# A change to a kernel

A Trainium2 kernel in Tile. Each change is traced through the code before it is run; then its result is given, and at the end why.

## The inputs

From the reference program:

~~~python
D_MODEL = 1024
BATCH = 1
SEQ = 512
DEPTH = 1
GRID_W = 64
CTX_LEN = 256
GLA_HEADS = 4
GLA_DK = 64
GLA_DV = 128
GLA_KEY = GLA_HEADS * GLA_DK
GLA_VAL = GLA_HEADS * GLA_DV
GLA_RANK = 16
GLA_CHUNK = 64
GATE_NORMALIZER = 16.0
POOL_WINDOWS = (2, 4, 8, 16)
POOL_GROUPS = 4
POOL_CH = 128
POOL_WIDTH = POOL_GROUPS * POOL_CH
N_BRANCHES = 2
N_EXPERTS = 16
D_EXPERT = 1024
EC_CAPACITY = 2
EPS = 1e-6
CTX_COLS = (GLA_KEY, GLA_VAL, GLA_RANK, GLA_RANK)
N_CTX_COLS = GLA_KEY + GLA_VAL + 2 * GLA_RANK
ALL_COLS = (N_CTX_COLS, GLA_KEY, GLA_VAL, POOL_WIDTH, N_BRANCHES * D_MODEL)
D_IN = N_CTX_COLS + GLA_KEY + GLA_VAL + POOL_WIDTH + N_BRANCHES * D_MODEL
DEPTH_2 = 2
HEAD_DIM = 64
ROPE_THETA = 10000.0
NORM_EPS = 1e-6
QUERY_BLOCK = 128
N_MEM = 256
SWA_HEADS = 8
SWA_KV_HEADS = 2
SWA_WINDOW = 128
NSA_HEADS = 8
NSA_KV_GROUPS = 2
NSA_CMP_BLOCK = 32
NSA_CMP_STRIDE = 16
NSA_SEL_BLOCK = 64
NSA_N_SEL = 16
NSA_WINDOW = 512
NSA_FORCE_BONUS = 1e4
MLA_HEADS = 8
N_BRANCH = 3
def setup_inputs(seed=0):
    out = dict(first_inputs(seed))
    for name, value in second_inputs(seed + 1).items():
        if name != "x":
            out[name + "_2"] = value
    return out
def setup_inputs(seed=0):
    import zlib
    import numpy as np
    out = dict(_drawn_inputs(seed))
    spreads = {}
    factors = {'ctx': 2.72,
     'c_ctx': 3.761,
     'norm1_g': 6.382,
     'norm2_g': 7.023,
     'b_decay': 6.935,
     'gla_norm_g': 8.0,
     'swa_sinks_2': 5.187,
     'nsa_pe_k_2': 8.0,
     'nsa_pe_v_2': 2.712,
     'mla_q_norm_2': 4.65,
     'mla_kv_norm_2': 2.802,
     'norm_xattn_2': 3.425}
    for name, (base, spread) in spreads.items():
        noise = np.random.default_rng([zlib.crc32(name.encode()), seed]).standard_normal(out[name].shape)
        drawn = base * np.exp(spread * noise) if base else spread * noise
        out[name] = jnp.asarray(drawn.astype(out[name].dtype))
    for name, factor in factors.items():
        out[name] = (out[name] * factor).astype(out[name].dtype)
    return out
~~~

## The kernel

This version passes the check below. Parts that the changes do not touch are left out, as marked.

~~~python
from contextlib import ExitStack
import concourse.bass as bass
import concourse.tile as tile
from concourse import mybir
F32 = mybir.dt.float32
F32R = mybir.dt.float32r
I32 = mybir.dt.int32
U8 = mybir.dt.uint8
AF = mybir.ActivationFunctionType
ALU = mybir.AluOpType
AX = mybir.AxisListType.X
P = 128
T = 512
NT = 4
CT = 256
D = 1024
ND = 8
EPS = 1e-6
NEG = -1e30
class Kern:
    def __init__(self, tc, a, out):
        self.tc, self.nc, self.a, self.out = tc, tc.nc, a, out
    NG, NF, NP = 10, 3, 8
    def bank(self, tag, bufs):
        return self.psum.tile([P, 512], F32, tag=tag, name=tag, bufs=bufs)
    def hi_lo(self, src, hi, lo, scale=None):
        nc = self.nc
        if scale is None:
            nc.scalar.copy(hi, src)
            nc.vector.tensor_tensor(lo, src, hi.bitcast(F32), op=ALU.subtract)
        else:
            nc.scalar.activation(hi, src, AF.Copy, scale=scale)
# ... lines 33 to 42 stand in the diff
    def piece(self, src, q, t=None):
        if t is None:
            t = self.ring.tile([P, 2, D], F32, tag="pc", name="pc", bufs=self.NP)
        self.nc.sync.dma_start(t, src[q * 256:(q + 1) * 256, :].rearrange("(k p) c -> p k c", p=P))
# ... lines 47 to 58 stand in the diff
        hi, lo = self.wtiles(nk, C)
        self.hi_lo(raw, hi, lo)
        return hi, lo
    def mm3(self, ps, w, x, ks, start=True, stop=True):
# ... lines 63 to 68 left out
    def proj_T(self, ps, w, c, M, x, n0, N, nk, start=True, stop=True, k0=0):
        self.mm3(
            ps,
            tuple((lambda k, t=t: t[:, k, c:c + M]) for t in w),
            tuple((lambda k, t=t: t[:, k, n0:n0 + N]) for t in x),
            [(k, k0 + k) for k in range(nk)], start, stop,
        )
    def proj_tok(self, ps, w, c, C, x, n0, nk, start=True, stop=True, k0=0):
        nc = self.nc
        for k in range(nk):
            xh, xl = (t[:, k0 + k, n0:n0 + P] for t in x)
            wh, wl = (t[:, k, c:c + C] for t in w)
            nc.tensor.matmul(ps, xh, wh, start=start and k == 0, stop=False)
            nc.tensor.matmul(ps, xh, wl, start=False, stop=False)
            nc.tensor.matmul(ps, xl, wh, start=False, stop=stop and k == nk - 1)
    def sq_acc(self, acc, src, first, N):
        nc = self.nc
        if first:
            nc.scalar.activation(acc, src, AF.Square)
            return
        sq = self.sp.tile([P, 512], F32, tag="tm", name="sq", bufs=5)
        nc.scalar.activation(sq[:, :N], src, AF.Square)
        nc.vector.tensor_tensor(acc, acc, sq[:, :N], op=ALU.add)
    def rsqrt(self, v, nt):
        nc = self.nc
        y, w = (self.sp.tile([P, 8], F32, tag="rs", name="rs", bufs=6)[:, :nt] for _ in range(2))
        nc.vector.tensor_scalar(y.bitcast(I32), v.bitcast(I32), 1, None, op0=ALU.logical_shift_right)
        nc.vector.tensor_scalar(y.bitcast(I32), y.bitcast(I32), -1.0, 1597463007.0, op0=ALU.mult, op1=ALU.add)
        for _ in range(3):
# ... lines 98 to 103 left out
        ps = self.bank(self.pst, 2)
# ... lines 105 to 111 left out
        ps = self.bank(self.pst, 2)
# ... lines 113 to 115 left out
    def rstd(self, acc, n, N, dst):
        self.spread(self.inv_rms(acc, n, N // P), N, dst)
    def load_rms(self, src, nt, dst, queue):
        nc, sp = self.nc, self.sp
        tms = []
        s = sp.tile([P, 8], F32, tag="rs", name="rs", bufs=6)[:, :nt]
        for t in range(nt):
            tm = self.cp.tile([P, D], F32, tag=f"tm{nt}", name="tm", bufs=nt)
            queue.dma_start(tm, src[t * P:(t + 1) * P, :])
            sq = self.cp.tile([P, D], F32, tag="tm2", name="sq", bufs=2) if nt == 4 else self.cp.tile([P, D], F32, tag="tm4", name="sq", bufs=4)
            nc.scalar.activation(sq, tm, AF.Square, accum_out=s[:, t:t + 1])
            tms.append(tm)
        nc.vector.tensor_scalar(s, s, 1.0 / D, EPS, op0=ALU.mult, op1=ALU.add)
# ... lines 129 to 134 left out
        for k in range(ND):
            ps = self.bank("t", 2)
            for t in range(nt):
                nc.tensor.transpose(ps[:, t * P:(t + 1) * P], tms[t][:, k * P:(k + 1) * P], self.ident)
            (nc.scalar.copy if k % 2 else nc.vector.tensor_copy)(dst[:, k], ps[:, :nt * P])
    def columns(self, name, parts, pool=None, queue=None):
        nc = self.nc
        n = sum(v.shape[0] // P for v in parts)
        rows = self.tmp("rows")[:, :P]
        cols = (pool or self.cst).tile([P, n], F32, name=name)
        r, offs = 0, []
        for v in parts:
            m = v.shape[0] // P
            (queue or nc.gpsimd).dma_start(rows[r:r + m, :], v.rearrange("(k p) -> k p", p=P))
            offs.append(r)
            r += m
        ps = self.bank(*(("pv", 1) if name in ("cols0", "cols1") else (self.pst, 2)))
        nc.tensor.transpose(ps[:, :n], rows[:n, :], self.ident[:n, :n])
        nc.vector.tensor_copy(cols, ps[:, :n])
        return cols, offs
    def run(self):
        tc, nc, a = self.tc, self.nc, self.a
# ... lines 157 to 168 stand in the diff
        src = self.a[name]
        t = (pool or self.cst).tile(list(src.shape), dt, name=name)
        self.nc.gpsimd.dma_start(t, src)
        return t
    def block1(self):
        tc, nc, a = self.tc, self.nc, self.a
        with tc.tile_pool(name="wp", bufs=1, reuse_waits="tile") as self.wp, tc.tile_pool(name="b1", bufs=1, reuse_waits="tile") as self.sp, tc.tile_pool(name="dr1", bufs=1, space=bass.MemoryType.DRAM) as self.dram:
            self.wps = [self.wp]
            with tc.tile_pool(name="psA", bufs=1, space=bass.MemoryType.PSUM, reuse_waits="tile") as self.psum:
                names = ["ada_b", "norm1_g", "norm2_g", "final_norm_g", "pool_scale", "gla_norm_g"]
                flat = [a[n] if len(a[n].shape) == 1 else a[n][0] for n in names]
                self.cv, _ = self.columns("cols0", [a["c"][0], a["c_ctx"]], queue=nc.sync)
                cols, off = self.columns("cols1", flat)
                self.c1 = {n: cols[:, o:o + v.shape[0] // P] for n, o, v in zip(names, off, flat)}
# ... lines 183 to 189 stand in the diff
        th = sp.tile([P, 2, ND], F32, name="cth")
        cv = self.cv.rearrange("p (i k) -> p i k", i=2)
        nc.scalar.activation(th, cv, AF.Tanh, scale=0.5)
# ... lines 193 to 195 left out
        self.hi_lo(cc, ch[:, 0], ch[:, 1])
        self.ch = ch.rearrange("p z i k -> p (z i) k")
        self.ada01 = self.cst.tile([P, 2, 16], F32, name="ada01")
    def ada_first(self, n):
        nc, sp = self.nc, self.sp
        w = self.a["ada_w"][0]
        ps = self.bank("s", 2)
        for q in range(4):
            if q % 2:
                raw = self.wraw(w, q * 256, 2, n * 512, 512)
            else:
                raw = self.cp.tile([P, 2, 512], F32, tag="aw", name="aw", bufs=3)
                nc.sync.dma_start(raw, w[q * 256:q * 256 + 256, n * 512:n * 512 + 512].rearrange("(k p) c -> p k c", p=P))
            w2 = ()
            if q % 2:
                w2 = self.wtiles(2, 512)
                self.hi_lo(raw, *w2)
            for i in range(2):
# ... lines 214 to 216 left out
                if not w2:
                    nc.tensor.matmul(ps[:4, :], self.ch[:, :, k].bitcast(F32), raw[:, i, :], start=k == 0, stop=False)
        row = self.cp.tile([4, 512], F32, tag="adarow", name="adarow", bufs=1)
        nc.scalar.copy(row, ps[:4, :])
        ps = self.bank("s", 2)
        for m in range(4):
            nc.tensor.transpose(ps[:, 4 * m:4 * m + 4], row[:, m * P:(m + 1) * P], self.ident[:4, :4])
        t = sp.tile([P, 4, 2, 2], F32, tag="adat", name="adat", bufs=2)
        nc.vector.tensor_copy(t, ps[:, 0:16].rearrange("p (m z i) -> p m z i", z=2, i=2))
        c = slice(4 * n, 4 * n + 4)
# ... lines 227 to 233 left out
    def ada_part(self, n, sp):
# ... lines 235 to 238 left out
        acc = sp.tile([P, 512], F32, tag="adaacc", name="adaacc", bufs=1)
        for q in range(4):
            raw = sp.tile([P, 2, 512], F32, tag="aw", name="aw", bufs=3)
# ... lines 242 to 248 left out
        ps = self.bank("t", 2)
# ... lines 250 to 266 left out
    def mixer1(self):
        tc, nc, a, sp = self.tc, self.nc, self.a, self.sp
        hx = tuple(sp.tile([P, ND, T], F32R, name=f"hx{i}") for i in range(2))
        og = tuple(sp.tile([P, 4, T], F32R, tag=f"og{i}", name="og", bufs=1) for i in range(2))
        W = a["w_in"][0]
# ... lines 272 to 274 left out
        with tc.tile_pool(name="gla0", bufs=1, reuse_waits="tile") as gp:
# ... lines 276 to 284 left out
            with tc.tile_pool(name="b1c", bufs=1, side="right", reuse_waits="tile") as cp:
# ... lines 286 to 337 left out
        self.cstb = self.late.enter_context(tc.tile_pool(name="cstb", bufs=1, side="right", reuse_waits="tile"))
        with tc.tile_pool(name="pm", bufs=1, side="right", reuse_waits="tile") as mo:
            pm = tuple(mo.tile([P, 4, T], F32R, name=f"pm{i}") for i in range(2))
            with tc.tile_pool(name="mo", bufs=1, side="right", reuse_waits="tile") as mo:
                y0 = mo.tile([P, ND, T], F32, name="ya")
                self.fill = [lambda f=f: self.after(f) for f in gates[self.NG:]] + [lambda c=c: self.merge(0, c, og, hx, y0) for c in range(ND)]
                with tc.tile_pool(name="plp", bufs=1, reuse_waits="tile") as pp:
# ... lines 345 to 362 left out
        self.mrp = right(self.mr, "mr")
# ... lines 364 to 366 left out
        return self.sp.tile([P, T], F32, tag="gate", name="gate", bufs=3)
# ... lines 368 to 373 left out
        ps = self.bank("mm", 3)
        self.proj_T(ps, w, 0, P, hx, 0, T, ND)
        g = self.gate_tile()
        nc.scalar.activation(g, ps, AF.Tanh, scale=0.5)
# ... lines 378 to 383 left out
        ps = self.bank("mm", 3)
# ... lines 385 to 389 left out
        nc.vector.scalar_tensor_tensor(t, g, 1.0, ps, op0=ALU.add, op1=ALU.mult)
        nc.gpsimd.tensor_tensor(t, t, y0[:, c], op=ALU.add)
        self.hi_lo(t, y[0][:, c], y[1][:, c], scale=0.5)
    def mixer1_out(self, y, xs, ep, freq, mem):
        nc, a = self.nc, self.a
        E, mp = 16, self.mrp
        wr, wr2 = (mp.tile([P, ND, E], F32, name=n) for n in ("wrt", "wr2"))
        nc.gpsimd.dma_start(wr, a["w_router"][0].rearrange("(k p) e -> p k e", p=P))
        nc.vector.tensor_tensor(wr2, wr, self.a2.unsqueeze(2).to_broadcast([P, ND, E]), op=ALU.mult)
        ps = self.bank("t", 2)
# ... lines 400 to 405 left out
        psr = self.bank("pv", 1)
        acc = self.sp.tile([P, 512], F32, tag="acc", name="acc", bufs=1)
        def rows(j):
# ... lines 409 to 438 left out
        ps = self.bank("t", 2)
# ... lines 440 to 452 left out
        ps = self.bank("t", 2)
# ... lines 454 to 476 left out
    def gla(self, gp, hx, kd, vt, la, og):
        nc, a, sp = self.nc, self.a, self.sp
        W = a["w_in"][0]
# ... lines 480 to 487 left out
        for h in range(4):
# ... lines 489 to 505 left out
            for o, n in ((0, NT), (T, 2)):
# ... lines 507 to 514 left out
                B, E, M = big("B", 2)[:, :N], big("E", 2)[:, :N], big("M", 2)[:, :N]
# ... lines 516 to 522 left out
                if o == 0:
# ... lines 524 to 527 left out
                    E = big("E", 2)[:, :N]
                    nc.scalar.activation(E, M, AF.Exp)
                    nc.vector.tensor_tensor(q2, qd, E, op=ALU.mult)
                    E = big("E", 2)[:, :N]
                    nc.scalar.activation(E, M, AF.Exp, scale=-1.0)
                    nc.vector.tensor_tensor(k3, kd[h][:, 0:T], E, op=ALU.mult)
                    M = big("M", 2)[:, :N]
# ... lines 535 to 538 left out
                E = big("E", 2)[:, :N]
# ... lines 540 to 580 left out
            for d in range(2):
                ps = self.bank("s", 2)
                r = slice(64 * d, 64 * d + 64)
                for t in range(NT):
                    tt = slice(t * P, (t + 1) * P)
# ... lines 586 to 596 left out
            th, sg = big("th"), big("sg", 4)
# ... lines 598 to 600 left out
            for t in range(NT):
                tt = slice(t * P, (t + 1) * P)
# ... lines 603 to 608 left out
            acc = sp.tile([P, 512], F32, tag="tm", name="oacc", bufs=5)
# ... lines 610 to 615 left out
    def pool_branch(self, pp, pm):
        nc, a = self.nc, self.a
        rows, cols = self.const("k_prow", pool=pp), self.const("k_pcol", pool=pp)
# ... lines 619 to 656 left out
    def moe(self):
        tc, nc, a, sp = self.tc, self.nc, self.a, self.sp
        E, CAP = 16, 64
        cst = self.cst
        xT = self.xT
        hh = self.hh
        oh = sp.tile([P, NT, E * CAP], F32R, name="oh")
        slot = sp.tile([P, NT, E], F32, name="slot")
        iota = self.const("k_iota", pool=sp)
        def one_hot(g, t):
            nc.vector.tensor_tensor(
                oh[:, t, g * 256:(g + 1) * 256].rearrange("p (e s) -> p e s", s=CAP),
                iota.unsqueeze(1).to_broadcast([P, 4, CAP]),
                slot[:, t, 4 * g:4 * g + 4].unsqueeze(2).to_broadcast([P, 4, CAP]), op=ALU.is_equal)
# ... lines 671 to 673 left out
        self.hi_lo(self.aff, affs[:, :, 0:E], affs[:, :, 32:48])
        with tc.tile_pool(name="moe0", bufs=1, reuse_waits="tile") as mp, tc.tile_pool(name="psB", bufs=1, space=bass.MemoryType.PSUM, reuse_waits="tile") as self.psum:
# ... lines 676 to 685 left out
            for t in range(NT):
                nc.tensor.transpose(ps[:, t * E:(t + 1) * E], aT[:, t * P:(t + 1) * P], self.ident[:E, :E])
# ... lines 688 to 692 left out
            nc.tensor.matmul(ps[:, 64:128], self.ones, mf, start=True, stop=True)
            tot = mp.tile([P, NT, E], F32, name="tot")
            nc.vector.tensor_copy(tot, ps[:, 64:128].rearrange("p (t e) -> p t e", e=E))
            nc.vector.tensor_scalar(slot, ps[:, 0:64].rearrange("p (t e) -> p t e", e=E), 1.0, None, op0=ALU.add)
            for t in range(1, NT):
                nc.vector.tensor_tensor(slot[:, t:NT], slot[:, t:NT], tot[:, t - 1:t].to_broadcast([P, NT - t, E]), op=ALU.add)
# ... lines 699 to 706 stand in the diff
            fill = []
            lp = ohT = None
            def pump(n=1):
                for f in fill[:n]:
                    f()
                del fill[:n]
            def gather(g):
                t4 = mp.tile([P, 4, ND, CAP], F32, tag="xg", name="xg", bufs=2)
                gc = slice(g * 256, (g + 1) * 256)
# ... lines 716 to 720 left out
                def factors():
# ... lines 722 to 726 left out
                    nc.scalar.copy(r, p[:, :256])
# ... lines 728 to 739 left out
            def slots():
                def turn(p):
                    ps = self.bank("sc", 1)
                    for t in range(NT):
                        nc.tensor.transpose(ps[:, t * P:(t + 1) * P], oh[:, t, p * P:(p + 1) * P].bitcast(F32), self.ident)
                    (nc.scalar.copy if p % 2 else nc.vector.tensor_copy)(ohT[:, p], ps)
                def weights(i):
                    ps = self.bank("sc", 1)
                    for t in range(NT):
                        nc.tensor.matmul(ps[:48, :], affs[:, t, :], oh[:, t, i * 512:(i + 1) * 512], start=t == 0, stop=t == NT - 1)
                    lo = mp.tile([E, 512], F32, tag="half", name="half", bufs=2)
                    nc.scalar.copy(lo, ps[32:48, :])
                    al = mp.tile([E, 512], F32, tag="gs", name="gs", bufs=2)
                    nc.vector.tensor_tensor(al, ps[0:E, :], lo, op=ALU.add)
                    pt = self.bank("sc", 1)
                    for e in range(8):
                        nc.tensor.transpose(pt[:CAP, e * E:(e + 1) * E], al[:, e * CAP:(e + 1) * CAP], self.ident[:E, :E])
                    nc.vector.tensor_copy(wgt[:, 8 * i:8 * i + 8], pt[:CAP, 8 * i:8 * i + 7 * (E + 1) + 1:E + 1])
                return [lambda i=i: weights(i) for i in range(2)] + [lambda p=p: turn(p) for p in range(E // 2)]
            def product(src, x, tag, pre=None):
                pss = [self.bank(tag, 2) for _ in range(2)]
                for q in range(4):
                    w = pre[q] if pre else self.piece(src, q)
                    for k in range(2):
                        c = 2 * q + k
                        for side in range(2):
                            h = (c + side) % 2
                            nc.tensor.matmul(pss[h][64 * side:64 * side + 64, :], x[:, c, :], w[:, k, h * 512:(h + 1) * 512],
                                             start=c < 2, stop=c > 5)
                    if q % 2:
                        pump()
                return pss
            def whole(ps, tag):
                b = mp.tile([CAP, 512], F32, tag="half", name="half", bufs=2)
                nc.scalar.copy(b, ps[64:128, :])
                s = mp.tile([CAP, 512], F32, tag=tag, name=tag, bufs=2)
                nc.vector.tensor_tensor(s, ps[0:64, :], b, op=ALU.add)
                return s
            acts, aTs, ys = {}, {}, {}
            def up(e):
                gps = product(a["w_gate_e"][0, e], xg[e], "g", None if e else self.pre)
                gs = [whole(ps, "gs") for ps in gps]
                for g in gs:
                    th = mp.tile([CAP, 512], F32, tag="half", name="th", bufs=2)
                    nc.scalar.activation(th, g, AF.Tanh, scale=0.5)
                    nc.vector.scalar_tensor_tensor(g, th, 1.0, g, op0=ALU.add, op1=ALU.mult)
                ups = product(a["w_up_e"][0, e], xg[e], "u")
                acts[e] = []
                for g, ps in zip(gs, ups):
                    u = whole(ps, "us")
                    nc.vector.tensor_tensor(u, u, g, op=ALU.mult)
                    acts[e].append(u)
            def turn(e):
                psT = self.bank("x", 1)
                for h, g in enumerate(acts.pop(e)):
                    for i in range(4):
                        f = 4 * h + i
                        nc.tensor.transpose(psT[:, f * CAP:(f + 1) * CAP], g[:, i * P:(i + 1) * P], self.ident[:CAP, :CAP])
# ... lines 798 to 811 stand in the diff
                    nc.vector.tensor_tensor(ys[p][1][r, c], y, ys[p][0][r, c].bitcast(F32), op=ALU.subtract)
            def scatter(ps_):
                def chunk(k):
# ... lines 815 to 818 left out
                            nc.tensor.matmul(ps, ys[p][i][:, k * P:(k + 1) * P], ohT[:, p, :], start=n == 0, stop=n == 2 * len(ps_) - 1)
                            n += 1
                    nc.vector.scalar_tensor_tensor(xT[:, k], ps, self.gt2[:, k:k + 1], xT[:, k], op0=ALU.mult, op1=ALU.add)
# ... lines 822 to 830 stand in the diff
                    if e == 0:
                        self.pres.close()
                        lp = self.pres.enter_context(tc.tile_pool(name="late", bufs=1, side="right", reuse_waits="tile"))
                        ohT = lp.tile([P, E // 2, T], F32R, name="ohT")
                        fill += slots()
                    if e % 4 == 0 and e + 4 < E:
                        fill += gather(e // 4 + 1)
                if e:
                    down(e - 1)
                    if e in (4, 8, 12):
                        fill += scatter([e // 2 - 2, e // 2 - 1])
                    elif e in (14, 16):
                        fill += scatter([e // 2 - 1])
                if e < E:
                    turn(e)
            pump(len(fill))
        self.pres.close()
        self.hhs.close()
    def unit(self, name, dt=F32R):
        return self.sp.tile([P, 512], dt, tag="un", name=name, bufs=self.NU)
    def tmp(self, name, dt=F32):
        return self.sp.tile([P, 512], dt, tag="tm", name=name, bufs=5)
    def block2(self):
# ... lines 854 to 856 left out
        with (
            tc.tile_pool(name="wp2", bufs=1, reuse_waits="tile") as self.wp,
            tc.tile_pool(name="cst2", bufs=1, reuse_waits="tile") as self.cst,
# ... lines 860 to 862 left out
        ):
            self.wps = [self.wp]
            tabs = []
            for i in range(4):
                t = self.cst.tile([P, T], F32, name=f"rope{i}")
# ... lines 868 to 873 left out
    def pump(self, n):
        for f in self.fill[:n]:
            f()
            if self.side:
                self.side.pop(0)()
        self.fill = self.fill[n:]
    def share(self, slots):
        self.pump(-(-len(self.fill) // slots))
    def constants2(self):
        nc, a, cst = self.nc, self.a, self.cstb
        names = ["norm_mix_2", "norm_xattn_2", "norm_mem_2", "norm_ffn_2", "mla_q_norm_2", "mla_kv_norm_2"]
        parts = [a[n][l] for l in range(2) for n in names] + [a["norm_final_2"]]
# ... lines 886 to 907 left out
        self.rot32f = cst.tile([32, 32], F32, name="rot32f")
        nc.gpsimd.dma_start(self.rot32f, a["k_rot"][0:32, P:P + 32])
        self.cmask = self.const("k_cmask", pool=cst)
        self.roped = self.dram0.tile([4, P, T], F32, name="roped")
        return self.const("k_freq", pool=cst)
    def rope_tables(self, sp, freq, i):
# ... lines 914 to 921 left out
        nc.scalar.activation(r, r, AF.Copy, scale=freq[:, i:i + 1])
# ... lines 923 to 930 left out
        nc.scalar.activation(r, r, AF.Sin, scale=0.5)
        nc.scalar.activation(r, r, AF.Square)
        nc.scalar.activation(r, r, AF.Copy, scale=-2.0, bias=1.0)
        nc.sync.dma_start(self.roped[2 * i], r)
    def memory_rows(self):
        nc = self.nc
        self.memd = self.dram0.tile([P, 2, 4, 512], F32, name="memd")
        two = lambda k: self.xT[:, k:k + 2].rearrange("p a c -> p (a c)")
        s = self.sp.tile([P, 8], F32, tag="rs", name="rs", bufs=6)[:, :2]
        for t in range(2):
            nc.sync.dma_start(two(4 + 2 * t), self.a["mem_2"][0, t * P:(t + 1) * P, :])
            nc.scalar.activation(two(2), two(4 + 2 * t), AF.Square, accum_out=s[:, t:t + 1])
        nc.vector.tensor_scalar(s, s, 1.0 / D, EPS, op0=ALU.mult, op1=ALU.add)
        r = self.rsqrt(s, 2)
        for t in range(2):
            nc.scalar.activation(two(4 + 2 * t), two(4 + 2 * t), AF.Copy, scale=r[:, t:t + 1])
        return [two(4 + 2 * t) for t in range(2)]
    def memory(self, tms, i):
# ... lines 949 to 962 stand in the diff
    def norm_start(self, g):
        acc = self.sp.tile([P, 512], F32, tag="acc", name="acc", bufs=1)
        return g, acc, ([], [])
    def norm_add(self, n, k, x, square=True):
        g, acc, h = n
        hi, lo = self.unit("nh"), self.unit("nl")
        self.hi_lo(x, hi, lo, scale=g[:, k:k + 1])
        h[0].append(hi)
        h[1].append(lo)
        if square:
            self.sq_acc(acc, x, k == 0, T)
    def rtile(self):
        return self.sp.tile([P, T], F32, tag="rstd", name="rstd", bufs=2)
    def norm_end(self, n):
        r = self.rtile()
        self.rstd(n[1], D, T, r)
        return n[2], r
    def first_norm(self):
        nc, xT = self.nc, self.xT
        gf = self.c1["final_norm_g"]
# ... lines 983 to 1005 stand in the diff
        nc.vector.scalar_tensor_tensor(v[:, 4:8], v[:, 0:4], EPS, v[:, 4:8], op0=ALU.mult, op1=ALU.add)
        y = self.rsqrt(v, 8)
        r1, r = self.rtile(), self.rtile()
        self.spread(y[:, 4:8], T, r)
        self.spread(y[:, 0:4], T, r1)
        xd = self.dram.tile([ND, P, 512], F32, name="xd0")
        def keep(k):
# ... lines 1013 to 1019 stand in the diff
    def mmT(self, ps, w, c, M, x, ks, start=True, stop=True, w0=0):
        nc = self.nc
        n = len(ks)
        for i, k in enumerate(ks):
            wh, wl = (t[:, w0 + i, c:c + M] for t in w)
            nc.tensor.matmul(ps, wh, x[0][k], start=start and i == 0, stop=False)
            nc.tensor.matmul(ps, wh, x[1][k], start=False, stop=False)
            nc.tensor.matmul(ps, wl, x[0][k], start=False, stop=stop and i == n - 1)
    def block128(self, src, c0, x, nk=ND, tag="mm"):
        w = self.wload(src, 0, nk, c0, P)
        ps = self.bank(tag, 2)
        self.mmT(ps, w, 0, P, x, range(nk))
        return ps
    def scaled(self, ps, r, name="sc"):
        t = self.tmp(name)
        self.nc.vector.tensor_tensor(t, ps, r, op=ALU.mult)
        return t
    def rope(self, ps, i, r=None):
        nc = self.nc
        cos, sin, rot = self.rope_t[i]
        if r is not None:
            ps = self.scaled(ps, r)
        hi, lo = self.sp.tile([P, 512], F32R, tag="qn", name="qn", bufs=4), self.sp.tile([P, 512], F32R, tag="qn", name="qn", bufs=4)
        self.hi_lo(ps, hi, lo)
        pr = self.bank("pt", 2)
        nc.tensor.matmul(pr, rot, hi, start=True, stop=False)
        nc.tensor.matmul(pr, rot, lo, start=False, stop=True)
        t1, t2 = self.tmp("t1"), self.tmp("t2")
        (nc.vector if r is None else nc.gpsimd).tensor_tensor(t1, ps, cos, op=ALU.mult)
        nc.vector.tensor_tensor(t2, pr, sin, op=ALU.mult)
        nc.vector.tensor_tensor(t1, t1, t2, op=ALU.add)
        return t1, hi, lo
    def q_stack(self, q, s, scale):
        nc = self.nc
        st = self.unit("qst")
        r, o = slice(64 * s, 64 * s + 64), slice(64 - 64 * s, 128 - 64 * s)
# ... lines 1056 to 1080 left out
        return self.sp.tile([P, n], F32, tag=name, name=name, bufs=4)
    def ptiles(self):
        return [self.sp.tile([P, n], F32, tag=f"p{i}", name="p", bufs=2) for i, n in enumerate((256, 256, 384, 512))]
    def flip(self, blocks):
# ... lines 1085 to 1089 left out
        hi = self.sp.tile([P, 512], F32R, tag="ph", name="ph", bufs=3)
        lo = self.sp.tile([P, 512], F32R, tag="pl", name="pl", bufs=3)
# ... lines 1092 to 1114 left out
    def causal_values(self, p, v, O, start=True, stop=True):
# ... lines 1116 to 1122 left out
        first = start
        for i, (blocks, uses) in enumerate(groups):
            f = self.flip([blk(*b) for b in blocks])
            for n, (c0, c1, j, o) in enumerate(uses):
                for z in range(2):
                    nc.tensor.matmul(O[:, o:o + c1 - c0], v[j], f[z][:, c0:c1], start=first,
                                     stop=stop and i == 2 and n == 1 and z == 1, skip_group_check=True)
                    first = False
# ... lines 1131 to 1174 left out
    def heads(self, each, out, n=1):
        oc, O, prev = [None], {}, None
        def done(h, i, use, p):
# ... lines 1178 to 1185 left out
            if h % 2:
                hi, lo = self.unit("oh"), self.unit("ol")
# ... lines 1188 to 1198 left out
    def layer(self, l, h, r, xd):
        nc, a, xT, g = self.nc, self.a, self.xT, self.g2[l]
        W = a["w_in_2"][l]
        fill = self.fill
# ... lines 1203 to 1219 left out
        def queries(gr):
            ps = self.bank("o", 2)
            for pp in range(2):
# ... lines 1223 to 1227 left out
                for t in range(NT):
                    o = ps[:, t * P + pp * 64:t * P + pp * 64 + 64]
                    tt = slice(t * P, (t + 1) * P)
# ... lines 1231 to 1251 left out
        def latent(i):
            t = self.scaled(self.block128(W, 2072 + i * P, h), r, "lat")
            nc.sync.dma_start(latd[i], t)
            if i in (0, 3):
                m["acc"] = self.sp.tile([P, 512], F32, tag="acc", name="acc", bufs=1)
# ... lines 1257 to 1260 left out
            t = self.sp.tile([P, 512], F32, tag="gt", name="gl", bufs=3)
# ... lines 1262 to 1264 left out
        def lat_norm():
            for key, i0, n, gl, y in (("ql", 0, 3, g["mla_q_norm_2"], m["ys"][0]), ("kl", 3, 2, g["mla_kv_norm_2"], m["ys"][1])):
# ... lines 1267 to 1269 left out
                for i in range(n):
                    t, hi, lo = self.tmp("lat"), self.unit("lh"), self.unit("ll")
# ... lines 1272 to 1294 left out
                        nc.tensor.transpose(pt[:, t * P:(t + 1) * P], m["pc"][gr][:, t * P:(t + 1) * P], self.ident)
# ... lines 1296 to 1327 left out
        t = self.sp.tile([P, 512], F32, tag="gt", name="gt", bufs=3)
        self.nc.vector.tensor_tensor(t, self.block128(W, 2744 + b * D + c * P, h), r, op=ALU.mult)
        self.nc.scalar.activation(t, t, AF.Tanh, scale=0.5)
        return t
    def branch(self, l, b, c, g, o, y=None):
        nc, xT = self.nc, self.xT
        W = self.a[("w_br_a_2", "w_br_b_2", "w_br_c_2")[b]][l]
        ps = self.block128(W, c * P, o, 4)
# ... lines 1336 to 1339 left out
        nc.vector.scalar_tensor_tensor(t, g, 1.0, ps, op0=ALU.add, op1=ALU.mult)
        nc.gpsimd.tensor_tensor(xT[:, c], xT[:, c], t, op=ALU.add)
        if b == 2:
            hi, lo = self.unit("yh"), self.unit("yl")
# ... lines 1344 to 1346 left out
    def misc(self, W, h, r, kpd):
        nc = self.nc
        raw = self.wp.tile([P, 1024], F32, tag="wr", name="wr", bufs=3)[:, :512].rearrange("p (k c) -> p k c", c=64)
# ... lines 1350 to 1352 left out
        w = self.wp.tile([P, 1024], F32R, tag="wh", name="wh", bufs=2).rearrange("p (k c) -> p k c", c=P)
        self.hi_lo(raw, w[:, :, 0:64], w[:, :, 64:128])
        ps = self.bank("mm", 2)
# ... lines 1356 to 1371 left out
        cos, sin, _ = self.rope_t[1]
# ... lines 1373 to 1432 left out
        nc.vector.reduce_max(m, e3, axis=AX)
# ... lines 1434 to 1436 left out
        nc.vector.reduce_sum(d, e3, axis=AX)
# ... lines 1438 to 1443 left out
    def mla_pe(self, l, ql, ped):
        nc, a = self.nc, self.a
        for g in range(2):
# ... lines 1447 to 1453 left out
            pe = [self.sp.tile([P, 512], F32R, tag="qn", name="pe", bufs=4) for _ in range(2)]
            self.hi_lo(q, *pe, scale=96 ** -0.5)
            for z in range(2):
                nc.sync.dma_start(ped[g, z], pe[z].bitcast(F32))
    def mla_pair(self, l, pp, ql, kl, ped, kpd, out):
        nc, a = self.nc, self.a
        tiles = [[self.unit("mq") for _ in range(4)] for _ in range(2)]
# ... lines 1461 to 1467 left out
        self.hi_lo(r4[:, :, :, 0:64], *(t.rearrange("p k (h e) -> p k h e", e=64) for t in w))
        ps = self.bank("mm", 2)
        self.mmT(ps, w, 0, P, ql, range(3))
        for s in range(2):
            self.hi_lo(ps[64 * s:64 * s + 64], tiles[s][0][0:64], tiles[s][1][0:64], scale=96 ** -0.5)
        r4 = self.wraw(a["mla_w_kv_b_2"][l], 0, 2, pp * 256, 256).rearrange("p k (h e) -> p k h e", e=P)
        w = self.wtiles(4, P)
        wk, wv = tuple(t[:, 0:2] for t in w), tuple(t[:, 2:4] for t in w)
        self.hi_lo(r4[:, :, :, 0:64], *(t.rearrange("p k (h e) -> p k h e", e=64) for t in wk))
        self.hi_lo(r4[:, :, :, 64:128], *(t.rearrange("p k (h e) -> p k h e", e=64) for t in wv))
        ps = self.bank("mm", 2)
        self.mmT(ps, wk, 0, P, kl, range(2))
        for s in range(2):
            self.hi_lo(ps[64 * s:64 * s + 64], tiles[s][2][0:64], tiles[s][3][0:64])
        ps = self.bank("mm", 2)
        for t in range(NT):
            tt = slice(t * P, (t + 1) * P)
            for k in range(2):
                nc.tensor.matmul(ps[:, tt], kl[0][k][:, tt], wv[0][:, k, :], start=k == 0, stop=False)
                nc.tensor.matmul(ps[:, tt], kl[0][k][:, tt], wv[1][:, k, :], start=False, stop=False)
                nc.tensor.matmul(ps[:, tt], kl[1][k][:, tt], wv[0][:, k, :], start=False, stop=k == 1)
        p4 = ps.rearrange("p (t h d) -> p t h d", h=2, d=64)
        for s in range(2):
            v = self.unit("mv").rearrange("p (t d) -> p t d", d=P)
# ... lines 1492 to 1502 stand in the diff
                for z in range(2):
                    m = self.unit("mh")
                    nc.sync.dma_start(m.bitcast(F32), self.memd[:, z, i])
                    hm[z].extend(m[:, 256 * s:256 * s + 256] for s in range(2))
        def part(i):
            raw = self.wraw(W, 0, ND, i * P, P)
            w = self.wtiles(ND, P)
            nc.scalar.copy(w[0], raw)
            (nc.gpsimd if pool else nc.vector).tensor_tensor(w[1], raw, w[0].bitcast(F32), op=ALU.subtract)
            ps = self.bank("mm", 2)
            self.mmT(ps[:, :256], w, 0, P, hm, range(ND))
            t = self.sp.tile([P, 512], F32R, tag="gt", name="xkv", bufs=3)
            if i < 4:
                self.hi_lo(ps[:, :256], t[:, 0:256], t[:, 256:512])
            else:
                f = self.tmp("xv")
                nc.scalar.copy(f[:, :256], ps[:, :256])
                pt = self.bank("pt", 2)
                for q in range(2):
# ... lines 1522 to 1528 stand in the diff
        self.pump(3)
        kv = []
        for i in range(8):
            t = self.unit("xkv")
            nc.sync.dma_start(t.bitcast(F32), self.kvd[l][i])
            kv.append(t.rearrange("p (n c) -> p n c", n=2))
        out = ([], [])
        def query(hd, tag="mm"):
            q = self.unit("xq"), self.unit("xql")
            self.hi_lo(self.scaled(self.block128(a["w_xq_2"][l], hd * P, h, tag=tag), r), *q, scale=sc)
            return q
        def probs(hd, q):
# ... lines 1541 to 1543 left out
            for u in range(2):
                s = self.bank("s", 2)
                c = slice(2 * u, 2 * u + 2)
                for i in range(2):
                    t = 2 * u + i
                    o, tt = s[:, i * 256:(i + 1) * 256], slice(t * P, (t + 1) * P)
                    nc.tensor.matmul(o, q[0][:, tt], kt[:, 0], start=True, stop=False)
                    nc.tensor.matmul(o, q[0][:, tt], kt[:, 1], start=False, stop=False)
                    nc.tensor.matmul(o, q[1][:, tt], kt[:, 0], start=False, stop=True)
                nc.vector.tensor_reduce(nm[:, c], s.rearrange("p (t c) -> p t c", t=2), op=ALU.max, axis=AX, negate=True)
# ... lines 1554 to 1560 left out
        def values(hd, p):
            vt = kv[4 + hd]
            O = self.bank("o", 2)
            for j in range(2):
                f = self.flip([p[t][:, j * P:(j + 1) * P] for t in range(NT)])
                c = slice(j * P, (j + 1) * P)
# ... lines 1567 to 1569 left out
            hi, lo = self.unit("xoh"), self.unit("xol")
# ... lines 1571 to 1589 left out
    def ffn(self, l, h, r):
        nc, a, xT = self.nc, self.a, self.xT
        F = 2816
        W, Wd = a["w_gate_up_2"][l], a["w_down_2"][l]
# ... lines 1594 to 1596 left out
        for f0, nf in ((0, 13), (13, 9)):
            act = ([], [])
            for f in range(f0, f0 + nf):
# ... lines 1600 to 1606 left out
                hi, lo = self.unit("ah"), self.unit("al")
# ... lines 1608 to 1628 left out
        nc, sp, x = self.nc, self.sp, self.xT
        if j == 0:
            self.facc = sp.tile([P, 512], F32, tag="acc", name="acc", bufs=1)
# ... lines 1632 to 1653 left out
def constants():
# ... lines 1655 to 1657 left out
    same = (i[:, None] // 64) == (i[None, :] // 64)
    lo = i[:, None] <= i[None, :]
# ... lines 1660 to 1678 left out
    for n, dim in enumerate((64, 32)):
        half = dim // 2
# ... lines 1681 to 1719 left out
~~~

## The check

Each version is built for the chip and then run in the instruction-level simulator with its race detector on. The run must end, and the outputs must be finite and agree with the reference within bounds. A version can fail by a data race, a semaphore race, a deadlock, NaN or inf, wrong values, a read of memory that it has not written, or a refusal by the build. The simulator fills memory that was never written with NaN and refuses most reads of bytes that still belong to an earlier tile. Tile gives a tile its slot at its first write; tiles of one tag take their slots in the order in which the code first writes them, while other ready work may be reordered; a deadlock over slots is found when the kernel is built.

## Change 1, to the kernel above

~~~diff
--- before.py
+++ after.py
@@ -33,10 +33,7 @@
             nc.vector.scalar_tensor_tensor(lo, src, scale, hi.bitcast(F32), op0=ALU.mult, op1=ALU.subtract)
     def wraw(self, src, r0, nk, c0, C):
         self.nraw += 1
-        if self.ring:
-            raw = self.ring.tile([P, 2, D], F32, tag="pc", name="wr", bufs=self.NP)[:, 0]
-        else:
-            raw = self.wps[self.nraw % len(self.wps)].tile([P, 1024], F32, tag="wr", name="wr", bufs=3)
+        raw = self.wps[self.nraw % len(self.wps)].tile([P, 1024], F32, tag="wr", name="wr", bufs=3)
         raw = raw[:, :nk * C].rearrange("p (k c) -> p k c", c=C)
         self.lastw = self.nc.sync.dma_start(raw, src[r0:r0 + nk * P, c0:c0 + C].rearrange("(k p) c -> p k c", p=P)).ins
         return raw
@@ -47,12 +44,8 @@
         return t
     def wtiles(self, nk, C):
         self.nw += 1
-        if self.ring:
-            t = self.ring.tile([P, 2, D], F32R, tag="pc", name="wh", bufs=self.NP)
-            hi, lo = t[:, 0], t[:, 1]
-        else:
-            wp = self.wps[self.nw % len(self.wps)]
-            hi, lo = (wp.tile([P, 1024], F32R, tag=tag, name=tag, bufs=2) for tag in ("wh", "wl"))
+        wp = self.wps[self.nw % len(self.wps)]
+        hi, lo = (wp.tile([P, 1024], F32R, tag=tag, name=tag, bufs=2) for tag in ("wh", "wl"))
         return tuple(t[:, :nk * C].rearrange("p (k c) -> p k c", c=C) for t in (hi, lo))
     def wload(self, src, r0, nk, c0, C):
         raw = self.wraw(src, r0, nk, c0, C)
@@ -157,12 +150,14 @@
         with tc.tile_pool(name="cst", bufs=1, reuse_waits="tile") as self.cst, tc.tile_pool(name="dr0", bufs=1, space=bass.MemoryType.DRAM) as self.dram0, ExitStack() as self.late:
             cst = self.cst
             self.pst = "t"
-            self.nraw, self.nw, self.ring = 0, 0, None
+            self.nraw, self.nw = 0, 0
             self.fill, self.side, self.kvd = [], [], [self.dram0.tile([8, P, 512], F32, name=f"kv{l}") for l in range(2)]
             self.xT = cst.tile([P, ND, T], F32, name="xT")
             self.ident = self.const("k_ident")
             self.ones = cst.tile([P, P], F32, name="ones")
             nc.vector.memset(self.ones, 1.0)
+            self.pick = cst.tile([P, 1], F32, name="pick")
+            nc.vector.reduce_sum(self.pick, self.ident[:, 0:P:32], axis=AX)
             self.block1()
             self.block2()
     def const(self, name, dt=F32, pool=None):
@@ -183,7 +178,6 @@
                 self.mixer1()
         with tc.tile_pool(name="ring", bufs=1, reuse_waits="tile") as self.ring, tc.tile_pool(name="moe", bufs=1, reuse_waits="tile") as self.sp:
             self.moe()
-        self.ring = None
     def ada_start(self):
         nc, sp = self.nc, self.sp
         cc = self.cc = sp.tile([P, 2, ND], F32, name="cc")
@@ -699,8 +693,7 @@
             nc.vector.tensor_tensor(slot, slot, mk, op=ALU.mult)
             for t in range(NT):
                 one_hot(0, t)
-            for f in self.mem_kv(0, range(8), True, tuple([h[:, k] for k in range(ND)] for h in self.hm)):
-                f()
+            self.mem_kv0()
         self.mr.close()
         with tc.tile_pool(name="moe1", bufs=1, reuse_waits="tile") as mp, tc.tile_pool(name="psC", bufs=1, space=bass.MemoryType.PSUM, reuse_waits="tile") as self.psum:
             xg = {}
@@ -798,14 +791,27 @@
                 t = mp.tile([P, ND, CAP], F32, tag="aT", name="aT", bufs=2)
                 nc.scalar.activation(t, psT.rearrange("p (k s) -> p k s", s=CAP), AF.Copy, scale=0.5)
                 aTs[e] = t
+            def half(src, x, h):
+                ps = self.bank("y", 2)
+                for q in range(2):
+                    t = self.ring.tile([P, 2, D], F32, tag="pc", name="pc", bufs=self.NP).rearrange("p a c -> p (a c)")
+                    t = t.rearrange("p (k c) -> p k c", c=512)
+                    nc.sync.dma_start(t, src[q * 512:(q + 1) * 512, h * 512:(h + 1) * 512].rearrange("(k p) c -> p k c", p=P))
+                    for k in range(4):
+                        c = 4 * q + k
+                        s = 64 * (c % 2)
+                        nc.tensor.matmul(ps[s:s + 64, :], x[:, c, :], t[:, k, :], start=c < 2, stop=c > 5)
+                pump()
+                return ps
             def down(e):
-                yps = product(a["w_down_e"][0, e], aTs.pop(e), "y")
+                W, x = a["w_down_e"][0, e], aTs.pop(e)
+                yps = product(W, x, "y") if e < E - 1 else None
                 p, s = divmod(e, 2)
                 if s == 0:
                     ys[p] = tuple(lp.tile([P, D], F32R, tag=f"y{i}", name=f"y{i}", bufs=2) for i in range(2))
                 r = slice(64 * s, 64 * s + 64)
                 for h in range(2):
-                    y = whole(yps[h], "yo")
+                    y = whole(yps[h] if yps else half(W, x, h), "yo")
                     c = slice(h * 512, h * 512 + 512)
                     nc.vector.tensor_scalar(y, y, wgt[:, e:e + 1], None, op0=ALU.mult)
                     nc.scalar.copy(ys[p][0][r, c], y)
@@ -822,9 +828,7 @@
                 return [lambda k=k: chunk(k) for k in range(ND)]
             for f in gather(0):
                 f()
-            for g in range(1, 4):
-                for t in range(NT):
-                    one_hot(g, t)
+            fill += [lambda g=g, t=t: (one_hot(g, t), one_hot(g, t + 1)) for g in range(1, 4) for t in (0, 2)]
             for e in range(E + 1):
                 if e < E:
                     up(e)
@@ -949,14 +953,14 @@
         nc = self.nc
         g, g1 = (self.g2[l]["norm_mem_2"] for l in range(2))
         if i == 0:
-            self.hm = tuple(self.mrp.tile([P, ND, 256], F32R, name=f"hm{i}") for i in range(2))
+            self.hm = self.mrp.tile([P, ND, 256], F32, name="hm")
         ps = self.bank("t", 2)
         m = [self.tmp("m", F32R) for _ in range(2)]
         for s in range(2):
             k, c = 2 * i + s, slice(256 * s, 256 * s + 256)
             for t in range(2):
                 nc.tensor.transpose(ps[:, s * 256 + t * P:s * 256 + (t + 1) * P], tms[t][:, k * P:(k + 1) * P], self.ident)
-            self.hi_lo(ps[:, c], *(h[:, k] for h in self.hm), scale=g[:, k:k + 1])
+            nc.vector.tensor_scalar(self.hm[:, k], ps[:, c], g[:, k:k + 1], None, op0=ALU.mult)
             self.hi_lo(ps[:, c], *(h[:, c] for h in m), scale=g1[:, k:k + 1])
         for z in range(2):
             nc.sync.dma_start(self.memd[:, z, i], m[z].bitcast(F32))
@@ -983,23 +987,24 @@
         n = self.norm_start(self.g12)
         for k in range(ND):
             self.norm_add(n, k, xT[:, k], False)
-        acc = n[1]
-        psr = self.bank("o", 2)
+        psr = [self.bank("o", 2) for _ in range(2)]
         for k in range(ND):
-            sq = self.unit("sq", F32)
-            nc.gpsimd.tensor_tensor(sq, xT[:, k], xT[:, k], op=ALU.mult)
-            nc.tensor.matmul(psr[0:1, :], self.ones[:, 0:1], sq, start=k == 0, stop=k == ND - 1)
-            sg = self.unit("sg", F32) if k else acc
+            q = slice(32 * (k % 4), 32 * (k % 4) + 32)
+            sq, sg = (self.unit(s, F32) for s in ("sq", "sg"))
+            if k % 2:
+                nc.scalar.activation(sq, xT[:, k], AF.Square)
+            else:
+                nc.gpsimd.tensor_tensor(sq, xT[:, k], xT[:, k], op=ALU.mult)
             nc.scalar.activation(sg, xT[:, k], AF.Square, scale=gf[:, k:k + 1])
-            if k:
-                nc.vector.tensor_tensor(acc, acc, sg, op=ALU.add)
-        row = self.tmp("row")
-        nc.scalar.copy(row[0:1, :], psr[0:1, :])
+            for ps, s in zip(psr, (sq, sg)):
+                nc.tensor.matmul(ps[q, :], self.ones[:, 0:32], s, start=k < 4, stop=k > 3)
+        rows = [self.tmp("row") for _ in range(2)]
+        nc.scalar.copy(rows[0], psr[0])
+        nc.vector.tensor_copy(rows[1], psr[1])
         ps = self.bank("pt", 2)
-        for t in range(NT):
-            tt = slice(t * P, (t + 1) * P)
-            nc.tensor.matmul(ps[:, 4 + t:5 + t], acc[:, tt], self.ones[:, 0:1], start=True, stop=True)
-            nc.tensor.matmul(ps[:, t:t + 1], row[0:1, tt], self.ones[0:1, 0:1], start=True, stop=True)
+        for i in range(2):
+            for t in range(NT):
+                nc.tensor.matmul(ps[:, 4 * i + t:4 * i + t + 1], rows[i][:, t * P:(t + 1) * P], self.pick, start=True, stop=True)
         v = self.sp.tile([P, 8], F32, name="v8")
         nc.vector.tensor_scalar(v, ps[:, :8], 1.0 / D, None, op0=ALU.mult)
         nc.vector.tensor_scalar(v[:, 0:4], v[:, 0:4], EPS, None, op0=ALU.add)
@@ -1013,7 +1018,7 @@
             t = self.tmp("xb")
             nc.vector.scalar_tensor_tensor(t, xT[:, k], gf[:, k:k + 1], r1, op0=ALU.mult, op1=ALU.mult)
             nc.sync.dma_start(xd[k], t)
-        self.fill += self.mem_kv(1, range(4))
+        self.fill += self.mem_kv(1, range(4), True)
         self.pump(4)
         self.side = [lambda k=k: keep(k) for k in range(ND)]
         return n[2], r, xd
@@ -1492,11 +1497,30 @@
             self.hi_lo(p4[:, :, s], v[:, :, 0:64], v[:, :, 64:128])
             t = tiles[s]
             out[2 * pp + s] = (t[0], t[1]), (t[2], t[3]), [v[:, i] for i in range(NT)]
-    def mem_kv(self, l, parts, pool=False, hm=None):
+    def mem_kv0(self):
+        nc, W = self.nc, self.a["w_xkv_2"][0]
+        for i in range(0, 8, 2):
+            w = self.ring.tile([P, 2, D], F32, tag="pc", name="pc", bufs=self.NP).rearrange("p a c -> p (a c)")
+            w = w.rearrange("p (k c) -> p k c", c=256)
+            nc.sync.dma_start(w, W[:, i * P:i * P + 256].rearrange("(k p) c -> p k c", p=P))
+            ps = self.bank("mm", 2)
+            for s in range(2):
+                c = slice(s * P, s * P + P)
+                for k in range(ND):
+                    lhs, rhs = (w[:, k, c], self.hm[:, k]) if i < 4 else (self.hm[:, k, c], w[:, k])
+                    nc.tensor.matmul(ps[:, s * 256:s * 256 + 256], lhs, rhs, start=k == 0, stop=k == ND - 1)
+            for s in range(2):
+                t = self.sp.tile([P, 512], F32R, tag="gt", name="xkv", bufs=4)
+                src, dst = ps[:, s * 256:s * 256 + 256], [t[:, z * 256:z * 256 + 256] for z in range(2)]
+                if i >= 4:
+                    src = ps.rearrange("p (q h d) -> p q h d", q=2, d=P)[:, :, s]
+                    dst = [z.rearrange("p (q d) -> p q d", d=P) for z in dst]
+                self.hi_lo(src, *dst)
+                nc.gpsimd.dma_start(self.kvd[0][i + s], t.bitcast(F32))
+    def mem_kv(self, l, parts, pool=False):
         nc, a = self.nc, self.a
         W = a["w_xkv_2"][l]
-        first = hm is None
-        hm = hm or ([], [])
+        hm = ([], [])
         d = self.kvd[l]
         def start():
             for i in range(4):
@@ -1522,7 +1546,7 @@
                     nc.tensor.transpose(pt[:, q * P:(q + 1) * P], f[:, q * P:(q + 1) * P], self.ident)
                 self.hi_lo(pt[:, :256], t[:, 0:256], t[:, 256:512])
             nc.sync.dma_start(d[i], t.bitcast(F32))
-        return [start] * first + [lambda i=i: part(i) for i in parts]
+        return [start] + [lambda i=i: part(i) for i in parts]
     def cross(self, l, h, r):
         nc, a, xT = self.nc, self.a, self.xT
         sc = 128 ** -0.5
~~~

### Trace

1. Hunks in order.
 - `wraw`/`wtiles`: the `self.ring` branch goes; all tiles come from `self.wps`, tags "wr", "wh", "wl".
 - `run`: `self.ring` is no longer set to None; `pick` [P,1] joins `cst`.
 - `block1`: `self.ring = None` is dropped.
 - `moe`: `mem_kv0()` replaces the inline `mem_kv(0, ...)`.
 - `down`: the last expert uses `half`, with bank "y" and ring tag "pc".
 - `one_hot` for groups 1 to 3 becomes six `fill` entries.
 - `memory`: `hm` is one F32 tile [P,8,256].
 - `first_norm`: both square sums go by matmul into quadrants of two "o" banks, then through `pick`.
 - `mem_kv(1, range(4), True)`: subtraction on GpSimd; the `hm` parameter goes.
 - `mem_kv0`: ring "pc", bank "mm", `sp` tag "gt" bufs 4, DRAM `kvd[0]`.

2. `wraw` without the ring. Could a caller still run in `moe`, where `wp` is closed? The printed caller there was `mem_kv(0, ...)`, now replaced. `mem_kv0`, `half` and `product` take ring tiles directly. `mem_kv(1, ...)` runs in block2, where `self.wps = [self.wp]` names wp2. `self.ring` is bound by the `with` that encloses `self.moe()`. No printed line reads `self.ring` before that except `piece` with `t=None`, whose early callers are left out; its line is unchanged, and a ring of None would already have failed there.

3. `pick`. `ident[:, 0:P:32]` takes columns 0, 32, 64, 96, so the sum is 1 on partitions 0, 32, 64, 96 and 0 elsewhere. The input is the `k_ident` DMA, and Tile orders the read after it. Output is fp32 in SBUF. In block2 `self.cst` is rebound, but the first `cst` pool encloses `block2()`, so the bytes live on. Growth is one small padded tile.

4. `memory` and `hm`. `nc.vector.tensor_scalar(self.hm[:, k], ps[:, c], g[:, k:k + 1], None, op0=ALU.mult)` has one PSUM tensor, one SBUF pointer scalar, and an SBUF output [P,256]. With i=0..3, k=2i+s covers 0..7. `hm` halves from 16 to 8 KiB in `mrp`, and `self.mr.close()` comes after `mem_kv0()`.

5. `mem_kv0` by hand.
 - i=0: the ring tile holds 2048 floats = 8 × 256; the DMA brings W[1024 rows, columns 0..255] as p k c. For s=0, k=0..7 the output is [128 dims, 256 rows] at columns 0..255; then s=1 at 256..511. The Trainium skill's PSUM page says `first_mm` clears a whole bank's written bits over the quadrants; does s=1 break s=0? All eight matmuls of s=0 are issued before s=1 starts, and data is not cleared. Closed.
 - i=4: lhsT is `hm[:, k, c]`, rhs `w[:, k]` [128,256]; the output is memory block s by (h,d). The evacuation `rearrange("p (q h d) -> p q h d", q=2, d=P)[:, :, s]` takes head s as [P,2,128] into (q d). The old path transposed block q into columns q*P, the same layout.
 - i=6: slots 6 and 7 are written, so all eight `kvd[0]` entries are.
 Both operands are F32. `hi_lo` has one PSUM input per instruction and the F32R output is seen through bitcast. The GpSimd DMA has F32 on both sides, so no cast. Four "pc" tiles replace sixteen; "gt" grows one 2 KiB buffer, while this path no longer takes `tmp` tiles in the moe pool.

6. `one_hot` in `fill`. Is any `oh` group read before its write? `gather(0)` runs first; groups 0 were written in moe0. `fill` starts with six entries. `up(0)` has two products, each pumping at q=1 and q=3: four entries go, writing groups 1 and 2. Then `slots()` (10 entries) and `gather(1)` follow the two for group 3. `weights(0)` reads columns 0..511, `weights(1)` 512..1023, both behind group 3. The queue is first-in first-out. Closed.

7. Does the delay of two break another deadline?
 - `wgt`: `up(1)` pumps group 3 twice, then weights(0) and weights(1); `down(0)` multiplies by `wgt` after that. On time, with no slack needed from `down`.
 - `xg[4]`: between `up(0)` and `up(4)` there are 3×4 + 3×2 = 18 pumps. For the queue to be empty before `up(4)`, before the change 10 + L had to fit, L being the length of `gather(1)`; now 12 + L, so for that L ≤ 6. The return list of `gather` is left out. One bank holds two 256-column chunks, so 8 chunks may pair to 4, and with `factors` this would give 5; eight single chunks plus `factors` would be 9. L of 7 or 8 would leave entries over at `up(4)` and cannot be excluded, so this stays a small open risk.
 - With L=5 the queue holds 17 items against 18 pumps and is empty before `up(4)`; later states equal the previous ones.

8. `half` at e=15. `t` is 2048 floats as 4 × 512; q=0 covers rows 0..511, q=1 rows 512..1023. c=0..7, s=0 for even, 64 for odd; starts at c=0,1, stops at c=6,7, on disjoint quadrant pairs. `whole` adds both sides. Each h takes one "y" bank of two, and its two pumps in all match `product`. The last fill of 8 from e=14 is used by 4 + 2 + 2. `scatter([7])` is queued after `down(15)`. Closed.

9. `first_norm` matmuls. k=0..3 start quadrants 0..3, k=4..7 accumulate and stop them. Do four open groups in a bank clash? The skill's PSUM page makes the zero region bank × quadrants written, and M=32 at 0/32/64/96 writes one quadrant each. Base 96 is legal: the TensorE page lists column positions 0/32/64/96. All K are 128, one row tile, so the row-tile collision warning does not apply.

10. Its evacuation. All 128 partitions of both banks are written, so `rows` holds no stale bytes. lhsT `rows[i][:, 128 columns]` times `pick` sums four quadrants' first rows, each holding two k: all eight. Columns 0..3 are unweighted, 4..7 weighted, as `v[:, 0:4]` and `v[:, 4:8]` expect. The eight matmuls each start in the shared bank but nothing accumulates later. Units per trip are still two beside the 16 held by `h`; "tm" uses two of five; "o" both buffers.

11. `n[1]` is now a tile never written or read. By slot-at-first-write it takes no slot of tag "acc"; a later `acc` tile is free to take it. What the builder does with such a tile beyond that is not shown.

12. `mem_kv(1, range(4), True)`: GpSimd subtracts SBUF `raw` and `w[0]`, no PSUM. `[start] + ...` equals the old list when `hm` was None; `start` fills the empty `hm` before any part.

13. Weighing. No fault follows from the printed lines. The riskiest new accesses are the `gather(1)` deadline, met when its list has at most six entries, and the four-quadrant sums, closed by `start=k < 4, stop=k > 3` on separate quadrants. The forecast is a pass.

Verdict before the run: it passes the check (chance of passing: 79 in 100).

### Result

The version deadlocked.

~~~text
DeadlockException: Deadlock detected!
Tile gs_4559 (needed by I-4560, InstTensorTensor from kernel.py::746) is waiting for a slot of tag 'gs' (without tag= or offset=, a tile's tag is its name) of pool 'moe1' (bufs=2); all of that tag's slots are held by gs_4526, gs_4530.
Tile pc_4842 (needed by I-4843, InstDMACopy from kernel.py::43) is waiting for a slot of tag 'pc' (without tag= or offset=, a tile's tag is its name) of pool 'ring' (bufs=8); all of that tag's slots are held by pc_4731, pc_4737, pc_4749, pc_4755, pc_4779, pc_4785, pc_4797, pc_4803.
Tile u_4729 (needed by I-4733, InstMatmult from kernel.py::760) is waiting for a slot of tag 'u' (without tag= or offset=, a tile's tag is its name) of pool 'psC' (bufs=2); all of that tag's slots are held by u_4538, u_4539.
If the tiles on a line above must be live at the same time, raise bufs= for their tag or give some of them another tag.
  line 1740, in kernel: with tile.TileContext(nc, schedule_with_timeline_sim=True) as tc:
~~~

## Trying a fix

`gs_4559` is `al` of `weights(0)`; `gs_4526` and `gs_4530` are the two `gs` tiles of `up(1)`, held until `nc.vector.tensor_tensor(u, u, g, op=ALU.mult)`. The change queues six `one_hot` entries, but `up(0)` pumps four. The remaining two take the pumps of `up(1)`'s gate product, so both `weights` run in its up product. There `al` waits for `gs`, `weights(0)` keeps the one "sc" bank, and `weights(1)` cannot write `lo`. That "half" tile precedes those of `whole(ps, "us")`, so `u_4538` and `u_4539` stay held, `u_4729` waits, and prefetched pieces fill the ring before `pc_4842`. A repair must put both `weights` back before `up(1)` takes its `gs` tiles. Four entries do so without another buffer.

~~~diff
--- before.py
+++ after.py
@@ -829,5 +829,5 @@
             for f in gather(0):
                 f()
-            fill += [lambda g=g, t=t: (one_hot(g, t), one_hot(g, t + 1)) for g in range(1, 4) for t in (0, 2)]
+            fill += [lambda n=n: [one_hot(1 + j // 4, j % 4) for j in range(n, n + 3)] for n in range(0, 12, 3)]
             for e in range(E + 1):
                 if e < E:
~~~

Four entries of three cover all twelve `one_hot` calls and match the four pumps of `up(0)`. The queue is then empty when `slots()` joins, so both `weights` run in the gate product of `up(1)`, as in the kernel that passed, and the `gather(1)` deadline returns to its old place. No buffer is added. The remaining risk is a second fault that the deadlock hid, in `half` or in `first_norm` with its unwritten `acc`. A pass is likely. Chance of passing: 84 in 100.

The patched version passed the check.

The pass confirms that the deadlock is gone and that the patched version has no second fault that the check finds; the patched version was not run on a chip. It cures the fault: all twelve `one_hot` calls stay deferred, in threes rather than pairs. The cause's "A repair must put both `weights` back" is too strong for the wait for "gs" taken alone, since a tag of its own for `al` would also remove it; but that tag alone would leave 12 + L entries for the 18 pumps before `up(4)`, so it is not shown to be a repair. No run tested that, nor any other hunk alone.

## Why change 1 failed

By the message and the stated slot rule, a tile waits until a holder of its tag is released. A wait becomes a deadlock when that release depends on work behind the waiting tile. Before the change nothing but the place of the `weights` entries in the queue protected these lines: `fill` was empty through `up(0)`, so both `weights` took and released their "gs" slots in the "g" product of `up(1)`, before `up` asked for its own.

On a chip. The build stops while the instructions are being ordered, so no program exists and nothing reaches a chip.

The trace in hindsight. Step 7 counted correctly: "`up(1)` pumps group 3 twice, then weights(0) and weights(1)", then closed with "On time". It tested when `wgt` and `xg[4]` are needed, and did not ask which tiles are live at the pump where `weights` now lands. The printed lines answer that: `up` fills both "gs" slots before `ups = product(a["w_up_e"][0, e], xg[e], "u")` and releases them after it.

The same step's open risk about `xg[4]` is not what the message reports. The patched version restores the earlier count: 10 + L entries, with 18 pumps before `up(4)`. Step 13 named that deadline and the quadrant sums as the riskiest places, and so missed the slots; its sentence "No fault follows from the printed lines" was false.

To carry over. When a change adds, removes or reorders entries in a queue of deferred work that other code pumps, recount which pump runs each later entry, and check the tags it allocates against the tiles that the surrounding function holds across that pump.
